# A change to a kernel

A Trainium2 kernel in Tile. Each change is traced through the code before it is run; then its result is given, and at the end why.

## The inputs

From the reference program:

~~~python
D_MODEL = 1024
BATCH = 1
SEQ = 256
DEPTH = 2
DEC_BATCH = 8
DEC_SEQ = 1
PAST_LEN = 1024
PAGE_SIZE = 128
N_A_LAYERS = DEPTH // 2
N_B_LAYERS = DEPTH - N_A_LAYERS
SSM_GROUP = 16
N_SSM_GROUPS = D_MODEL // SSM_GROUP
SSM_STATE = 64
DT_MIN = 1e-3
DT_MAX = 1e-1
DIL_WINDOWS = (128, 512, 2048)
DIL_RATES = (1, 4, 16)
N_DIL = 3
HEADS_PER_GROUP = 8
HEAD_DIM = 64
ATTN_WIDTH = HEADS_PER_GROUP * HEAD_DIM
D_FF = 2816
EPS = 1e-6
NEG = -1e30
kernel_name = 'yoco_s5_dilated_alibi_macaron'
~~~

The reference program's inputs, by name, type and shape:

~~~text
x_prompt: float32 [1, 256, 1024]
x_sample: float32 [8, 1, 1024]
state_ssm_re: float32 [1, 8, 64, 64]
state_ssm_im: float32 [1, 8, 64, 64]
cache_kv_w128: float32 [8, 128, 2, 8, 64]
cache_kv_w512: float32 [8, 512, 2, 8, 64]
cache_kv_w2048: float32 [8, 1024, 2, 8, 64]
norm_ffn1: float32 [2, 1024]
ffn1_w_in: float32 [2, 1024, 5632]
ffn1_w_out: float32 [2, 2816, 1024]
norm_mix: float32 [2, 1024]
norm_ffn2: float32 [2, 1024]
ffn2_w_in: float32 [2, 1024, 5632]
ffn2_w_out: float32 [2, 2816, 1024]
norm_kv: float32 [1024]
norm_final: float32 [1024]
ssm_log_dt: float32 [1, 64]
ssm_lambda_re: float32 [1, 64, 64]
ssm_lambda_im: float32 [1, 64, 64]
ssm_b_re: float32 [1, 64, 64, 16]
ssm_b_im: float32 [1, 64, 64, 16]
ssm_c_re: float32 [1, 64, 16, 64]
ssm_c_im: float32 [1, 64, 16, 64]
ssm_d: float32 [1, 64, 16]
glu_w: float32 [1, 1024, 2048]
glu_b: float32 [1, 2048]
attn_w_q: float32 [1, 1024, 1536]
attn_w_kv: float32 [1024, 3072]
attn_w_o: float32 [1, 512, 1024]
~~~

## The kernel

This version passes the check below. Parts that the changes do not touch are left out, as marked.

~~~python
import contextlib
import math
import numpy as np
import concourse.bass as bass
from concourse import mybir
F32 = mybir.dt.float32
F32R = mybir.dt.float32r
I32 = mybir.dt.int32
AF = mybir.ActivationFunctionType
ALU = mybir.AluOpType
AX = mybir.AxisListType
PSUM = bass.MemoryType.PSUM
P = 128
KC = 8
NPR = 256
NS = 8
N = NPR + NS
HC = 22
# ... lines 19 to 48 stand in the diff
MIRROR_STEPS = 3
LAG_STEPS = 4
PARAM_STEPS = 8
WARM0, WARM1 = 12, 6
NBLK = 4 * (2 * HC * KC + HC * KC) + 16 * KC + 12 * KC + 24 * KC + 8 * 4
def weight_plan():
    plan = []
# ... lines 56 to 70 left out
    for kind, j in KVQ:
        for g in range(3):
            c = 4 * g + j if kind == "q" else 8 * g + (4 if kind == "v" else 0) + j
            plan.append(("attn_w_q" if kind == "q" else "attn_w_kv", 0, [(k, c) for k in range(KC)]))
# ... lines 75 to 78 left out
class Program:
    def __init__(self, tc, I, O):
        self.tc, self.nc, self.I, self.O = tc, tc.nc, I, O
# ... lines 82 to 95 left out
    def name(self, s):
        self.uid += 1
        return f"{s}_{self.uid}"
    def T(self, pool, shape, tag, dt=F32, bufs=1):
        return pool.tile(list(shape), dt, tag=tag, name=self.name(tag), bufs=bufs)
    def bank(self, tag):
        pool, n = self.ps[tag]
        return pool.tile([P, 512], F32, tag=tag, bufs=n, name=self.name(tag))
# ... lines 104 to 107 left out
    def ts(self, out, a, s1, op0, s2=None, op1=None, eng=None):
        e = eng or self.nc.vector
        if op1 is None:
            e.tensor_scalar(out=out, in0=a, scalar1=s1, scalar2=None, op0=op0)
        else:
            e.tensor_scalar(out=out, in0=a, scalar1=s1, scalar2=s2, op0=op0, op1=op1)
    def stt(self, out, a, s, b, op0, op1):
        self.nc.vector.scalar_tensor_tensor(out=out, in0=a, scalar=s, in1=b, op0=op0, op1=op1)
    def tt(self, out, a, b, op, eng=None):
        (eng or self.nc.vector).tensor_tensor(out=out, in0=a, in1=b, op=op)
    def mul(self, out, a, b, eng=None):
        self.tt(out, a, b, ALU.mult, eng)
    def add(self, out, a, b, eng=None):
        self.tt(out, a, b, ALU.add, eng)
    def sub(self, out, a, b, eng=None):
        self.tt(out, a, b, ALU.subtract, eng)
# ... lines 124 to 133 left out
    def high(self):
# ... lines 135 to 138 left out
        if self.plan[n][0] == "attn_w_o":
            x = self.T(self.kv, [P, 2, 1024], "vc", F32R, bufs=4)
            hi, lo = x[:, 0], x[:, 1]
        else:
            hi = self.T(self.wp, [P, 1024], "whi", F32R, bufs=3)
            lo = self.T(self.wp, [P, 1024], "wlo", F32R, bufs=3)
        self.nc.scalar.copy(hi[:, :m], self.raws[n][:, :m])
        self.conv.append([(hi[:, i:i + P], lo[:, i:i + P]) for i in range(0, m, P)])
        self.todo.append((lo[:, :m], self.raws[n][:, :m], hi.bitcast(F32)[:, :m]))
    def low(self, n=None):
        while self.todo and (n is None or n > 0):
            self.sub(*self.todo.pop(0), eng=self.nc.gpsimd if self.lows in self.pool_lows else None)
# ... lines 151 to 166 left out
    def block(self, name, layer, c, acts, k0=0, tag="mm"):
        w = self.slab(name, layer, [(k0 + k, c) for k in range(len(acts))])
        pt = self.bank(tag)
        for k, a in enumerate(acts):
            self.mm3(pt[:, :N], w[k], a, k == 0, k == len(acts) - 1)
        self.high()
        return pt
    def pair(self, specs, acts, tag="mm", between=None, at=0):
        n = len(acts)
        mm = self.nc.tensor.matmul
        ws = [self.slab(name, layer, [(k0 + k, c) for k in range(n)], i) for i, (name, layer, c, k0) in enumerate(specs)]
        pts = [self.bank(tag)[:, :N] for _ in specs]
        for pt, w in zip(pts, ws):
# ... lines 180 to 182 left out
        for pt, w in zip(pts, ws):
# ... lines 184 to 188 left out
            self.high()
# ... lines 190 to 194 left out
    def split(self, pool, tag, src, scale=None, mid=None):
        nc = self.nc
        hi = self.T(pool, [P, N], tag + "h", F32R)
        lo = self.T(pool, [P, N], tag + "l", F32R)
# ... lines 199 to 242 left out
        pt = self.bank("aux")
# ... lines 244 to 252 left out
    def parts(self):
        ss, sq = self.ss
        hi = self.T(self.wk, [P, N], "t1", F32R, bufs=2)
        lo = self.T(self.wk, [P, N], "t2", F32R, bufs=2)
# ... lines 257 to 266 left out
    def hg(self, c, which, tag="hg"):
        g = self.gains[:, which, c:c + 1]
        return self.split(self.act, f"{tag}{c}", self.h[c], g)
    def ffn(self, which, layer, hg, post, norm, filler=iter(()), hurry=False):
# ... lines 271 to 273 left out
        for third, (a, b) in enumerate(THIRDS):
            hid = []
            for i in range(a, b):
                t1 = self.T(self.wk, [P, N], "t1", bufs=2) if r is not None else None
                if i == 0:
# ... lines 279 to 289 left out
                    t1 = self.T(self.wk, [P, N], "t1", bufs=2)
# ... lines 291 to 326 left out
    def build(self):
        tc, nc, I = self.tc, self.nc, self.I
# ... lines 329 to 331 left out
            tc.tile_pool(name="weights", bufs=1) as self.wp,
# ... lines 333 to 336 left out
        ):
# ... lines 338 to 348 left out
            self.ident = self.cp.tile([P, P], F32, name="ident")
            with tc.tile_pool(name="s5", bufs=1) as self.s5:
# ... lines 351 to 366 left out
                hg = []
# ... lines 368 to 374 left out
                def add(a, b):
                    self.add(sq[a], sq[a], sq[b])
# ... lines 377 to 408 left out
                hg = self.s5_mixer(self.banks(some, "ps1", aux=1))
# ... lines 410 to 412 left out
            with tc.tile_pool(name="kvp", bufs=1) as self.kv:
# ... lines 414 to 431 left out
                hg, nxt2 = nxt, []
# ... lines 433 to 437 left out
                hg = self.attention(nxt2, kvt)
# ... lines 439 to 450 left out
    def s5_load(self):
        nc, I, s5 = self.nc, self.I, self.s5
# ... lines 453 to 456 left out
        self.s0 = s5.tile([P, 2, GP, NS], F32, name="s0")
# ... lines 458 to 481 left out
        self.ts(c, c, 1.0, ALU.add, eng=e)
# ... lines 483 to 490 left out
        self.ts(k, k, 12582912.0, ALU.add, eng=e)
# ... lines 492 to 504 left out
    def s5_build(self):
        nc, I, s5 = self.nc, self.I, self.s5
# ... lines 507 to 549 left out
        bank = self.bank("auxq")
# ... lines 551 to 564 left out
        self.ts(self.glub, self.glub, 0.5, ALU.mult, eng=pg)
        fetch(0, "br", "bc")
        for _ in range(PARAM_STEPS):
            yield
        for q in range(4):
            for k in range(4):
                nc.scalar.copy(qr[32 * (3 - k):32 * (3 - k) + 32, :, q], qn[32 * q:32 * q + 32, :, k])
            if q % 2:
                yield
        e = [u, [sm("e") for _ in range(2)]]
        tp = [sm("tp") for _ in range(2)]
# ... lines 576 to 585 left out
        def rotation():
            e_, m = e, 1
            while m < 32:
                n = min(GP, 256 // m)
                for g in range(0, GP, n):
                    gs = slice(g, g + n)
                    big = [self.T(s5, [P, 256], f"P{j}", bufs=1) for j in range(2)]
                    eb = [e_[0][j][:, gs, None].to_broadcast([P, n, m]) for j in range(2)]
# ... lines 594 to 602 left out
            self.ts(rot[1][:, :, 0], e_[0][1], -1.0, ALU.mult, eng=pg)
        rots = rotation()
        ni = self.T(s5, [P, 4, 4, 32], "A", bufs=1)
# ... lines 606 to 608 left out
        hv = ((slice(0, 64), slice(0, 16)), (slice(64, 128), slice(16, 32)))
        spare = self.inj[0][:, 28:32].rearrange("p (o g) q -> p o (g q)", o=2)
        place = {}
        def matrices(c):
            bbz, g0 = bbz2[c % 2], g02[c % 2]
            gs = slice(4 * c, 4 * c + 4)
            br, bc = src["br"], src["bc"]
            tn = [bank[:, 256:].rearrange("p (a b c) -> p a b c", a=4, b=4), self.T(s5, [P, 4, 4, 16], "D1", bufs=1)]
            qb = [qr[:, j, :, gs, None].to_broadcast([P, 4, 4, 16]) for j in range(2)]
            pg.memset(self.Tm[:, gs], 0.0)
            for o, op in enumerate((ALU.subtract, ALU.add)):
                self.mul(tn[0], br[:, o], qb[0])
                self.mul(tn[1], br[:, 1 - o], qb[1])
                nv = ni.rearrange("p g b t -> p b g t")
                for k in range(2):
                    bs = slice(2 * k, 2 * k + 2)
# ... lines 625 to 629 left out
            cr, ci = (bc[:, k, :, None, :].to_broadcast([P, 4, 4, 16]) for k in (2, 3))
            pr, pi, npi = (z[:, gs, 1:5, None].to_broadcast([P, 4, 4, 16]) for z in (ap[0], ap[1], nap))
            for o, (y0, y1) in enumerate(((pr, pi), (npi, pr))):
# ... lines 633 to 638 left out
                self.sub(out, tg[0], tg[1], pg)
# ... lines 640 to 645 left out
            cb = [self.ccs[:, j, None, gs, None].to_broadcast([P, 2, 4, 16]) for j in range(2)]
            for j in range(2):
                self.mul(tb[j], bc[:, 0:2], cb[j], pg)
            for ps_, cs in hv:
                self.sub(bbz[0][ps_, :, cs], tb[0][ps_, 0], tb[1][ps_, 1], pg)
                self.add(bbz[1][ps_, :, cs], tb[0][ps_, 1], tb[1][ps_, 0], pg)
                nc.scalar.copy(g0[0][ps_, :, cs], bc[ps_, 2])
                nc.scalar.mul(g0[1][ps_, :, cs], bc[ps_, 3], -1.0)
# ... lines 654 to 656 left out
        def lags(c):
            bbz, g0 = bbz2[c % 2], g02[c % 2]
            gs = slice(4 * c, 4 * c + 4)
            for o in range(2):
                x = place.pop((c, o))
                for ps_, cs in hv:
                    nc.scalar.copy(self.G[o][ps_, gs, :, cs], x[ps_])
            for _ in range(LAG_STEPS):
                yield
            kp = self.bank("aux")
            for part in range(2):
                for o in range(2):
                    for j in range(4):
# ... lines 670 to 674 left out
                        nc.tensor.matmul(out, bbz[o][:, j], rhs, start=(o == 0), stop=(o == 1),
                                         tile_position=(0, 32 * j))
# ... lines 677 to 681 left out
            for j in range(4):
                for s in range(4):
                    nc.scalar.copy(self.Tm[32 * s:32 * s + 32, c * 4 + j, s:4], ks[32 * j:32 * j + 32, 0:4 - s])
# ... lines 685 to 690 left out
        def spread():
            going = []
            for n in range(5 * KC + LAG_STEPS + 5):
# ... lines 694 to 704 left out
                if n in (5 * KC + 1, 5 * KC + 2):
                    clear(("A", "br")[n - 5 * KC - 1])
                yield
        yield from spread()
        for _ in rots:
# ... lines 710 to 712 left out
        for _ in range(MIRROR_STEPS):
            yield
        nc.scalar.copy(rot[0][:, :, 1:32], rot[0][:, :, 63:32:-1])
        yield
        nc.scalar.mul(rot[1][:, :, 1:32], rot[1][:, :, 63:32:-1], -1.0)
    def s5_up(self, c):
        nc = self.nc
        h, g = self.h[c], self.gains[:, 1, c:c + 1]
# ... lines 721 to 728 stand in the diff
        for j in range(4):
            for s in range(4):
                nc.tensor.matmul(pt[32 * s:32 * s + 32, j * 80:j * 80 + 80], self.ident[:, 32 * j:32 * j + 32],
                                 up[:, s], start=True, stop=True, tile_position=(0, 32 * s))
    def s5_scale(self, c, rr):
        u = self.ur[c] = self.T(self.act, [P, 4, 80], f"hg{c}h")
        self.mul(u, self.selb.pop(c)[:, :320].rearrange("p (a b) -> p a b", b=80),
                 rr[:, None, :].to_broadcast([P, 4, 80]))
    def s5_mixer(self, pool):
        nc, wk, s5 = self.nc, self.wk, self.s5
        pg = nc.gpsimd
        self.selb = {}
        for c in range(4):
            self.s5_sel(c, "mm" if c else "aux")
# ... lines 743 to 750 stand in the diff
                for i, z in enumerate(self.ss):
                    nc.tensor.matmul(out, self.ones.bitcast(F32)[:, 0:32], cols(z, s), start=(i == 0), stop=(i == 1),
                                     tile_position=(0, 32 * s))
        for c in range(4, 8):
            self.s5_up(c)
        self.s5_sel(4, "mm")
# ... lines 757 to 759 left out
        acc, glu, hg = [], [], []
# ... lines 761 to 764 left out
        big = [self.T(s5, [P, GP // 2, NS], f"D{j}", bufs=1) for j in range(2)]
        pg.tensor_copy(big[0][:, 0, 0:1], rr[:, 0:1])
        for gs in (slice(0, 16), slice(16, 32)):
            ab = [self.ap[j][:, gs, 1, None].to_broadcast([P, GP // 2, NS]) for j in range(2)]
            self.cmul([self.fins[:, j, gs] for j in range(2)], [self.s0[:, j, gs] for j in range(2)], ab, big, pg)
        xs = [z[:, 0:8].rearrange("p g q -> p (g q)")[:, :592].rearrange("p (o g m) -> p o g m", o=2, g=4)
# ... lines 771 to 779 left out
        wide = lambda z, gs, n=64: z[:, None, gs].to_broadcast([P, 2, 4, n])
        def stage_m(c):
            gs = slice(4 * c, 4 * c + 4)
            tmp = zb["t"] = self.T(s5, [P, 2, 4, 64], "A")
# ... lines 784 to 791 left out
        def decay(c):
            gs = slice(4 * c, 4 * c + 4)
            nc.scalar.copy(dec[:, :, 1:], self.mag4[:, gs, None].to_broadcast([P, 4, 63]))
        def stage_s(c):
            tmp = zb["t"]
            self.add(wb[:, 0], wb[:, 0], tmp[:, 1])
            self.sub(wb[:, 1], wb[:, 1], tmp[:, 0])
            z = zb[c] = self.T(s5, [P, 2, 4, 64], "br")
            flat = lambda x: x.rearrange("p a b -> p (a b)")
            for o in range(2):
                nc.vector.tensor_tensor_scan(out=flat(z[:, o]), data0=flat(dec), data1=flat(wb[:, o]), initial=0.0,
                                             op0=ALU.mult, op1=ALU.add)
            if c < KC - 1:
                decay(c + 1)
        def stage_x(c):
            z = zb.pop(c)
            gs = slice(4 * c, 4 * c + 4)
            x = xs[c % 2]
# ... lines 810 to 815 left out
            nc.scalar.copy(x[:, :, :, 0:8], self.s0[:, :, gs])
            xv = x[:, :, :, 9:73]
            self.mul(xv, z, wide(rot[0], gs), e)
# ... lines 819 to 824 left out
            self.sub(xv[:, 0], xv[:, 0], q[1], e)
            self.add(xv[:, 1], xv[:, 1], q[0], e)
        def last(c):
            nc.scalar.copy(self.fin[:, :, 4 * c:4 * c + 4], xs[c % 2][:, :, :, 72])
        def stage_y(c):
            x, u = xs[c % 2], self.ur[c]
            yp = self.bank("aux")
            for s in range(4):
                c0 = 0 if s == 0 else 8
                d0 = 0 if s == 0 else 8 + 64 * s
                for k in range(3):
                    for j in range(4):
# ... lines 837 to 841 left out
                        nc.tensor.matmul(yp[32 * j:32 * j + 32, d0:72 + 64 * s], w, a,
                                         start=(k == 0), stop=(k == 2), tile_position=(0, 32 * j))
            y = yp[:, :N]
            nc.scalar.activation(y, y, AF.Gelu_apprx_tanh)
            hi, lo = (self.T(self.act, [P, N], f"hid{c}{z}", F32R) for z in "hl")
            nc.scalar.copy(hi, y)
            return y, hi, lo
        def stage_g(c, i):
            if i == 0:
                if c == 0:
                    glu.extend(self.bank("mm") for _ in range(2 * NB))
# ... lines 853 to 856 left out
            if i == 2 * NB - 1 and c % 2:
                self.high()
        def gate(o, pv, pz):
            t1 = self.T(wk, [P, N], "t1", bufs=2)
            t2 = self.T(wk, [P, N], "t2", bufs=2)
            nc.scalar.activation(t2, pz[:, :N], AF.Tanh, bias=self.glub[:, 8 + o:9 + o], scale=0.5)
            nc.scalar.activation(t1, pv[:, :N], AF.Identity, bias=self.glub[:, o:o + 1], scale=0.5)
# ... lines 864 to 872 stand in the diff
                self.low()
            self.flush()
        decay(0)
        for _ in range(WARM1):
            nc.tensor.matmul(vb[:, 0, :P], self.ones.bitcast(F32), self.ones.bitcast(F32), start=True, stop=True)
        self.s5_scale(0, rr)
# ... lines 879 to 883 left out
        for t in range(KC + 2):
# ... lines 885 to 894 left out
            if t >= 2:
                y, hi, lo = parts.pop(t - 2)
                self.sub(lo, y, hi.bitcast(F32))
                acc.append((hi, lo))
# ... lines 899 to 908 left out
        nc.sync.dma_start(self.O["sp"], self.fin)
        nc.sync.dma_start(self.O["ss"], self.fins)
# ... lines 911 to 913 left out
        p2 = [self.bank("aux")]
# ... lines 915 to 919 left out
        self.high()
        self.mm3(p2[0][:, :N], w[7], acc[7], False, True)
        t1 = gate(1, glu[2], glu[3])
        self.high()
        out(0, *t0)
        p2.append(self.block(*specs(2)[1], acc))
        out(1, *t1)
        out(2, *gate(2, *p2))
        for o in range(3, KC):
            ps = [self.block(*s, acc) for s in specs(o)]
            self.low(1)
            out(o, *gate(o, *ps))
# ... lines 932 to 938 stand in the diff
        self.dmask = kv.tile([P, 8, 64], F32, name="dmask")
        nc.sync.dma_start(self.dmask, I["dmask"])
        self.sel = kv.tile([P, 4], F32, name="sel")
        nc.sync.dma_start(self.sel, I["sel"])
        self.SS = [kv.tile([P, 323], F32, name=f"SS{q}") for q in range(2)]
        self.vs = kv.tile([P, 4, 3, NS], F32, name="vs")
        self.pn = kv.tile([P, 4, 3, NS], F32, name="pn")
        self.pr = kv.tile([P, 2, 3, 4], F32, name="pr")
# ... lines 947 to 949 left out
        self.load_k(0)
        self.v2 = None
        for q in range(2):
            for i in range(3):
                if q == 0 or i != 1:
                    self.load_v(q, i)
    def fetch(self, n):
        for _ in range(min(n, len(self.loads))):
            self.loads.pop(0)()
    def load_k(self, j):
        def load(q, g):
            t = self.T(self.kv, [P, 4, NKEY[g]], f"kc{g}", bufs=2)
# ... lines 962 to 966 left out
    def load_v(self, q, i):
        def load(b):
            if b == 0:
                if i < 2 or q == 0:
                    v = self.T(self.kv, [P, 4, 512], "vc", bufs=4)
# ... lines 972 to 977 left out
    def kvq(self, kind, g, j, acts, t, mid):
        nc, kv = self.nc, self.kv
        if kind == "q":
            pt = self.block("attn_w_q", 0, 4 * g + j, acts)
            x = self.T(self.act, [P, N], f"hid{4 + g}{'hl'[j % 2]}")
            self.stt(x, pt[:, :N], 0.125, self.rq, ALU.mult, ALU.mult)
            t[kind, g] = x
            mid()
            self.low()
# ... lines 987 to 1012 stand in the diff
        nc.gpsimd.memset(qb, 0.0)
# ... lines 1014 to 1023 stand in the diff
        for g, c0 in enumerate((0, 194, 129)):
            kc = self.kc.pop((j, q, g))
            for b in range(4):
                nc.tensor.matmul(pt[32 * b:32 * b + 32, c0:c0 + NKEY[g]], t["qb"][:, g, 4 * q + b], kc[:, b],
                                 start=True, stop=True, tile_position=(0, 32 * b))
        self.add(self.SS[q], self.sbias if j == 0 else self.SS[q], pt[:, :323])
    def exps(self, *ss):
        nc, kv = self.nc, self.kv
        ms = [self.T(kv, [P, 1], "m", bufs=4) for _ in ss]
        ls = [self.T(kv, [P, 1], "l", bufs=4) for _ in ss]
        for s, m, l in zip(ss, ms, ls):
            nc.vector.tensor_reduce(out=m, in_=s, axis=AX.X, op=ALU.max, negate=True)
            nc.scalar.activation(s, s, AF.Exp, bias=m, accum_out=l)
        return ls
    def scale(self, ss, ls):
# ... lines 1039 to 1101 stand in the diff
        self.sl = self.exps(*self.SS)
    def sample_norms(self):
        self.scale(self.SS, self.sl)
    def sample_turn(self, q):
        nc = self.nc
        z = self.bank("aux")
        ps_ = slice(64 * q, 64 * q + 64)
        for i, (c0, n) in enumerate(self.TILES):
            if i == 2:
                c0, n = c0 - 64 * q, n + 64 * q
            nc.tensor.transpose(z[:n, i * P:(i + 1) * P], self.SS[q][:, c0:c0 + n], self.ident)
        pT = self.T(self.kv, [P, 384], "spT", bufs=2)
        nc.scalar.copy(pT[:, 0:256], z[:, 0:256])
        nc.scalar.copy(pT[ps_, 256:384], z[ps_, 256:384])
        self.spT[q] = pT
    def sample_new(self):
        nc = self.nc
        for q in range(2):
            for g, c in enumerate(self.NEW):
                self.ts(self.pr[:, q, g], self.sel, self.SS[q][:, c:c + 1], ALU.mult)
        z = self.bank("aux")
# ... lines 1123 to 1126 left out
        for q in range(2):
            nc.scalar.copy(self.pn[:, :, :, 4 * q:4 * q + 4], zv[:, :, q].rearrange("p j (g b) -> p j g b", g=3))
    def sample_values(self, q):
        nc, kv = self.nc, self.kv
        o = self.bank("aux")
        for i, (c0, n) in enumerate(self.TILES):
            r0 = 64 * q if i == 2 else 0
            for b in range(4):
                nc.tensor.matmul(o[32 * b:32 * b + 32, :],
                                 self.spT[q][r0:r0 + n, i * P + 32 * b:i * P + 32 * b + 32], self.vc[q, i][:, b],
                                 start=(i == 0), stop=(i == 2), tile_position=(r0, 32 * b))
        om = self.om[q] = self.T(kv, [P, 4, NKEY[0]], "kc0", bufs=2).rearrange(
            "p a b -> p (a b)")[:, :512].rearrange("p (a b) -> p a b", b=64)
        self.mul(om, o.rearrange("p (a b) -> p a b", b=64), self.dmask)
    def sample_out(self, *js):
        nc, kv = self.nc, self.kv
        if js[0] == 0:
            z = self.bank("aux")
            zv = z[:, :32].rearrange("p (j b) -> p j b", b=NS)
# ... lines 1146 to 1148 left out
                                     self.om[q][:, 2 * j:2 * j + 2].rearrange("p a b -> p (a b)"),
                                     self.sel, start=True, stop=True)
            self.mo = self.T(kv, [P, 4, NS], "mo")
            nc.scalar.copy(self.mo, zv)
        a = slice(js[0], js[-1] + 1)
        self.mul(self.pn[:, a], self.pn[:, a], self.vs[:, a])
        for g in range(3):
# ... lines 1156 to 1163 stand in the diff
                   for j in range(4)]
        self.om, self.spT = {}, {}
        self.parts()
        t = [{} for _ in range(4)]
        parts = list(PARTS)
        def due(n):
            while parts and parts[0][0] <= n:
                part, *a = parts.pop(0)[1:]
                if part in ("scores", "probs", "norms", "turn", "tokens", "values", "sample_q", "sample_scores"):
# ... lines 1173 to 1175 left out
        for kind, j in KVQ:
            for g in range(3):
                self.kvq(kind, g, j, hq if kind == "q" else hkv, t[j], lambda: due(n + 0.5))
# ... lines 1179 to 1181 left out
            if (kind, j) == ("k", 0):
                self.rq = self.norm("r")
        hg = []
        ws, pts = [], []
        for o in range(WO):
# ... lines 1187 to 1189 left out
            pts.append(self.bank("mm" if o < 4 else "aux"))
# ... lines 1191 to 1193 left out
        for o in range(KC):
# ... lines 1195 to 1197 left out
            else:
                if o % 2 == 0:
                    w = self.slab("attn_w_o", 0, [(k, o + i) for i in range(2) for k in range(4)])
                pt = self.bank("mm")
                for k in range(4):
                    self.mm3(pt[:, :N], w[4 * (o % 2) + k], self.mg[k], k == 0, k == 3)
            self.add(self.h[o], self.h[o], pt[:, :N])
            self.flush()
            hg.append(self.hg(o, 6))
            self.square(o, ("sq", "t1", "t2")[o % 3])
            if o == KC - 1:
                self.flush()
            self.low()
# ... lines 1211 to 1226 stand in the diff
        sb[:, h, 0:128] = -sl[0] * (128 - np.arange(128))
        sb[:, h, 130:194] = -sl[2] * 16 * (64 - np.arange(64))
        sb[:, h, 195:323] = -sl[1] * 4 * (128 - np.arange(128))
    dm = np.zeros((4, 32, 8))
    dm[:, np.arange(8), np.arange(8)] = 1.0
    sel = np.zeros((4, 32, 4))
    for b in range(4):
        sel[b, :, b] = 1.0
    f = lambda a: np.ascontiguousarray(a.astype(np.float32))
    return {"bias": f(bias), "sbias": f(sb.reshape(P, 323)), "dmask": f(np.repeat(dm.reshape(P, 8, 1), 64, 2)),
            "sel": f(sel.reshape(P, 4)), "ident": np.eye(P, dtype=np.float32)}
def _pair(a):
    a = a.reshape((GP, 2, 64) + a.shape[2:])
    a = np.moveaxis(a, 0, 2)
    return a.reshape((P, GP) + a.shape[3:])
# ... lines 1242 to 1248 stand in the diff
    ldt = np.broadcast_to(v["ssm_log_dt"][0][:, None], (64, 64))
    A["ssm"] = np.stack([_pair(v["ssm_lambda_re"][0]), _pair(v["ssm_lambda_im"][0]), _pair(ldt)], 1)
    A["glub"] = v["glu_b"][0].reshape(16, P).T
    A["s0"] = np.stack([_pair(v[f"state_ssm_{z}"][0].transpose(1, 2, 0)) for z in ("re", "im")], 1)
    bc = [_pair(v["ssm_b_re"][0]), _pair(v["ssm_b_im"][0]),
          _pair(v["ssm_c_re"][0].transpose(0, 2, 1)), _pair(v["ssm_c_im"][0].transpose(0, 2, 1))]
    A["bc"] = np.stack(bc, 1).reshape(P, 4, KC, 4, 16).transpose(2, 0, 1, 3, 4)
    br = np.stack(bc[:2], 0).reshape(2, 4, 32, KC, 4, 16).transpose(3, 2, 0, 1, 4, 5)
    A["br"] = np.tile(br, (1, 4, 1, 1, 1, 1))
    dd = np.zeros((4, 32, KC, 32), np.float32)
    d = v["ssm_d"][0].reshape(KC, 4, 32)
    dd[:, np.arange(32), :, np.arange(32)] = d.transpose(2, 1, 0)
    A["dd"] = dd.reshape(P, KC, 32)
    caches = [v["cache_kv_w128"], v["cache_kv_w512"][:, ::4], v["cache_kv_w2048"][:, ::16]]
    for n, c in enumerate(caches):
        n_k = c.shape[1]
        k = c[:, :, 0].reshape(2, 4, n_k, 4, P)
        kc = np.zeros((4, 2, P, 4, n_k + 1), np.float32)
        o = 0 if n == 0 else 1
        kc[..., o:o + n_k] = k.transpose(3, 0, 4, 1, 2)
        A[f"kc{n}"] = kc
        A[f"vc{n}"] = c[:, :, 1].reshape(8, n_k, 512).transpose(1, 0, 2)
    return {k: np.ascontiguousarray(a) for k, a in A.items()}
_OUT = {"y": (P, KC, N), "kv": (24, P, N), "sp": (P, 2, GP), "ss": (P, 2, GP, NS)}
def kernel(**inputs):
# ... lines 1274 to 1276 left out
    v = {k: np.asarray(a) for k, a in inputs.items()}
    arrays = _arrays(v)
    nc = bacc.Bacc("TRN2", target_bir_lowering=False, num_devices=1)
    I = {k: nc.dram_tensor(f"in_{k}", a.shape, mybir.dt.from_np(a.dtype), kind="ExternalInput").ap()
         for k, a in arrays.items()}
    I["w"] = nc.dram_tensor("in_w", (NBLK * P * P,), F32, kind="ExternalInput").ap()
    O = {k: nc.dram_tensor(f"out_{k}", s, F32, kind="ExternalOutput").ap() for k, s in _OUT.items()}
    with tile.TileContext(nc) as tc:
        prog = Program(tc, I, O)
        prog.build()
    assert prog.woff == NBLK, (prog.woff, NBLK)
    w = np.empty((NBLK * P * P,), np.float32)
    off = 0
    for name, layer, blocks in prog.plan:
        m = v[name] if name == "attn_w_kv" else v[name][layer]
        n = len(blocks)
        dst = w[off:off + n * P * P].reshape(P, n, P)
        for i, (k, c) in enumerate(blocks):
            dst[:, i] = m[k * P:(k + 1) * P, c * P:(c + 1) * P]
        off += n * P * P
    arrays["w"] = w
# ... lines 1298 to 1303 stand in the diff
    sp = [unpair(r["out_sp"][:, k])[None, None] for k in range(2)]
    ss = [unpair(r["out_ss"][:, k]).transpose(2, 0, 1)[None] for k in range(2)]
    c = np.ascontiguousarray
    return (c(y[None, :NPR]), c(y[NPR:, None]), c(sp[0]), c(sp[1]),
            c(kv[0][None, 128:NPR]), c(kv[1][None, :NPR]), c(kv[2][None, :NPR]),
            c(ss[0]), c(ss[1]),
            c(kv[0][NPR:, None]), c(kv[1][NPR:, None]), c(kv[2][NPR:, None]))
~~~

## The check

Each version is built for the chip and then run in the instruction-level simulator with its race detector on. The run must end, and the outputs must be finite and agree with the reference within bounds. A version can fail by a data race, a semaphore race, a deadlock, NaN or inf, wrong values, a read of memory that it has not written, or a refusal by the build. The simulator fills memory that was never written with NaN and refuses most reads of bytes that still belong to an earlier tile. Tile gives a tile its slot at its first write; tiles of one tag take their slots in the order in which the code first writes them, while other ready work may be reordered; a deadlock over slots is found when the kernel is built.

## Change 1, to the kernel above

~~~diff
--- before.py
+++ after.py
@@ -19,30 +19,30 @@
 GP = 32
 EPS = 1e-6
 DIL = (1, 4, 16)
+ORDER = np.concatenate([np.arange(NPR, N), np.arange(NPR).reshape(-1, 4).T.ravel()])
 NCACHE = (128, 128, 64)
 NKEY = (129, 129, 65)
 THIRDS = ((0, 8), (8, 15), (15, 22))
 KVQ = (('k', 0), ('q', 0), ('k', 1), ('q', 1), ('q', 2), ('k', 2), ('k', 3), ('q', 3), ('v', 0), ('v', 1), ('v', 2), ('v', 3))
-PARTS = ((5.5, 'scores', 0, 1), (5.5, 'sample_q', 0), (6, 'scores', 0, 0), (6.5, 'probs', 0, 0), (7.5, 'norms', 0, 0),
-         (8, 'probs', 0, 1), (8, 'sample_scores', 0, 1), (8, 'sample_scores', 0, 0), (8.5, 'turn', 0, 0, 0),
-         (9, 'turn', 0, 0, 2), (9, 'load_k', 1), (10, 'norms', 0, 1), (10.5, 'turn', 0, 1, 0), (10.5, 'turn', 0, 0, 1),
-         (11.5, 'scores', 1, 0), (12, 'probs', 1, 0), (12, 'turn', 0, 1, 2), (12.5, 'norms', 1, 0), (13, 'turn', 0, 1, 1),
-         (13.5, 'scores', 1, 1), (13.5, 'probs', 1, 1), (13.5, 'sample_q', 1), (14, 'sample_scores', 1, 0),
-         (14, 'sample_scores', 1, 1), (14, 'load_k', 2), (15, 'norms', 1, 1), (15.5, 'turn', 1, 1, 0),
-         (15.5, 'turn', 1, 1, 1), (15.5, 'turn', 1, 0, 0), (16.5, 'turn', 1, 0, 2), (17.5, 'turn', 1, 1, 2),
-         (18, 'scores', 2, 1), (18.5, 'probs', 2, 1), (18.5, 'sample_q', 2), (19, 'turn', 1, 0, 1), (19.5, 'scores', 2, 0),
-         (20, 'sample_scores', 2, 1), (20, 'norms', 2, 1), (20, 'sample_scores', 2, 0), (20.5, 'load_k', 3),
-         (21, 'probs', 2, 0), (23, 'norms', 2, 0), (24, 'turn', 2, 0, 0), (24, 'turn', 2, 0, 1), (24, 'sample_q', 3),
-         (24.5, 'turn', 2, 0, 2), (24.5, 'scores', 3, 0), (25, 'sample_scores', 3, 1), (25, 'probs', 3, 0),
-         (25, 'sample_scores', 3, 0), (25, 'turn', 2, 1, 0), (26, 'turn', 2, 1, 1), (26, 'turn', 2, 1, 2),
-         (26, 'scores', 3, 1), (26, 'probs', 3, 1), (26, 'tokens', 0, 0), (26.5, 'tokens', 0, 1), (27, 'norms', 3, 0),
-         (27.5, 'tokens', 0, 2), (27.5, 'sample_probs'), (28, 'sample_norms'), (28, 'values', 0), (28.5, 'tokens', 1, 0),
-         (28.5, 'turn', 3, 0, 0), (28.5, 'sample_turn', 0), (28.5, 'turn', 3, 0, 2), (29, 'sample_new'),
-         (29.5, 'sample_turn', 1), (29.5, 'sample_values', 0), (30, 'tokens', 1, 1), (30, 'load_v', 1, 1),
-         (30.5, 'tokens', 1, 2), (31, 'norms', 3, 1), (31.5, 'turn', 3, 1, 0), (31.5, 'high'), (31.5, 'turn', 3, 0, 1),
-         (32, 'turn', 3, 1, 1), (32, 'tokens', 2, 0), (32.5, 'values', 1), (33, 'sample_values', 1), (33, 'tokens', 2, 2),
-         (33.5, 'tokens', 2, 1), (33.5, 'high'), (34, 'high'), (34.5, 'sample_out', 0, 1, 2), (34.5, 'tokens', 3, 0),
-         (35, 'values', 2), (36, 'high'), (36.5, 'tokens', 3, 1), (37, 'turn', 3, 1, 2), (37.5, 'sample_out', 3),
+PARTS = ((5.5, 'sample_q', 0), (5.5, 'scores', 0, 0), (6, 'scores', 0, 1), (6.5, 'probs', 0, 0), (7, 'probs', 0, 1),
+         (7.5, 'norms', 0, 0), (8, 'sample_scores', 0, 1), (8, 'sample_scores', 0, 0), (8.5, 'norms', 0, 1),
+         (9, 'turn', 0, 0, 0), (9, 'load_k', 1), (9.5, 'turn', 0, 0, 1), (10, 'turn', 0, 1, 0), (10.5, 'turn', 0, 1, 1),
+         (11.5, 'scores', 1, 0), (12, 'scores', 1, 1), (12.5, 'probs', 1, 0), (13, 'probs', 1, 1), (13.5, 'sample_q', 1),
+         (13.5, 'norms', 1, 0), (14, 'sample_scores', 1, 0), (14, 'sample_scores', 1, 1), (14, 'load_k', 2),
+         (14.5, 'norms', 1, 1), (15, 'turn', 1, 0, 0), (15.5, 'turn', 1, 0, 1), (16, 'turn', 1, 1, 0),
+         (16.5, 'turn', 1, 1, 1), (18, 'scores', 2, 0), (18.5, 'scores', 2, 1), (18.5, 'sample_q', 2),
+         (19, 'probs', 2, 0), (19.5, 'probs', 2, 1), (20, 'sample_scores', 2, 1), (20, 'norms', 2, 0),
+         (20, 'sample_scores', 2, 0), (20.5, 'load_k', 3), (21, 'norms', 2, 1), (21.5, 'turn', 2, 0, 0),
+         (22, 'turn', 2, 0, 1), (22.5, 'turn', 2, 1, 0), (23, 'turn', 2, 1, 1), (24, 'sample_q', 3),
+         (24, 'scores', 3, 0), (24.5, 'scores', 3, 1), (25, 'sample_scores', 3, 1), (25, 'sample_scores', 3, 0),
+         (25, 'probs', 3, 0), (25.5, 'probs', 3, 1), (26, 'tokens', 0, 0), (26, 'norms', 3, 0), (26.5, 'norms', 3, 1),
+         (27, 'sample_probs'), (27, 'turn', 3, 0, 0), (27.5, 'tokens', 0, 1), (27.5, 'tokens', 0, 2),
+         (28, 'sample_norms'), (28, 'values', 0), (28.5, 'turn', 3, 0, 1), (28.5, 'tokens', 1, 0),
+         (29, 'sample_turn', 0), (29, 'sample_new'), (29.5, 'sample_turn', 1), (29.5, 'sample_values', 0),
+         (30, 'turn', 3, 1, 0), (30, 'load_v', 1, 1), (30.5, 'tokens', 1, 1), (31, 'tokens', 1, 2),
+         (31.5, 'turn', 3, 1, 1), (31.5, 'high'), (32, 'values', 1), (32, 'tokens', 2, 0), (33, 'sample_values', 1),
+         (33.5, 'tokens', 2, 1), (33.5, 'high'), (34, 'tokens', 2, 2), (34, 'high'), (34.5, 'sample_out', 0, 1, 2),
+         (34.5, 'tokens', 3, 0), (35, 'values', 2), (36, 'high'), (36.5, 'tokens', 3, 1), (37.5, 'sample_out', 3),
          (37.5, 'tokens', 3, 2), (38, 'values', 3))
 WO = 3
 POOL_LOWS = (2, 3, 5, 6, 7, 8, 9, 12, 14, 17, 22, 23, 25, 28, 29, 30, 31, 33, 36, 37, 39, 40, 42)
@@ -721,8 +721,8 @@
         up = self.upk[c % 4]
         e = (lambda out, x: nc.scalar.activation(out, x, AF.Copy, scale=g)) if c > 3 else (
             lambda out, x: self.ts(out, x, g, ALU.mult))
-        e(up[:, :, 8:72], h[:, :NPR].rearrange("p (m s) -> p s m", s=4))
-        e(up.rearrange("p s (a b) -> p (s a) b", b=8)[:, 0::39], h[:, None, NPR:].to_broadcast([P, 2, NS]))
+        e(up[:, :, 8:72], h[:, NS:].rearrange("p (s m) -> p s m", s=4))
+        e(up.rearrange("p s (a b) -> p (s a) b", b=8)[:, 0::39], h[:, None, :NS].to_broadcast([P, 2, NS]))
     def s5_sel(self, c, tag):
         nc, up = self.nc, self.upk[c % 4]
         pt = self.selb[c] = self.bank(tag)
@@ -743,8 +743,8 @@
         vb = pool.tile([P, 2, 512], F32, tag="vv", bufs=1, name="auxv")
         wb = pool.tile([P, 2, 4, 64], F32, tag="ww", bufs=1, name="auxw")
         pt = wb.rearrange("p a b c -> p (a b c)")
-        prompt = lambda z, s: z[:, :NPR].rearrange("p (m s) -> p s m", s=4)[:, s]
-        sample = lambda z, s: z[:, None, NPR:].to_broadcast([P, 2, NS])
+        prompt = lambda z, s: z[:, NS + 64 * s:NS + 64 * s + 64]
+        sample = lambda z, s: z[:, None, :NS].to_broadcast([P, 2, NS])
         for s in range(4):
             x = pt[32 * s:32 * s + 32]
             for out, cols in ((x[:, 8:72], prompt), (x[:, :80].rearrange("p (a b) -> p a b", b=8)[:, 0::9], sample)):
@@ -864,9 +864,7 @@
             return t1, t2
         def out(o, t1, t2):
             self.stt(t1, t2, 1.0, t1, ALU.add, ALU.mult)
-            h = self.h[o][:, :NPR].rearrange("p (m s) -> p m s", s=4)
-            self.add(h, h, t1[:, NS:].rearrange("p (s m) -> p m s", s=4))
-            self.add(self.h[o][:, NPR:], self.h[o][:, NPR:], t1[:, :NS])
+            self.add(self.h[o], self.h[o], t1)
             self.square(o)
             hg.append(self.hg(o, 2))
             if o < KC - 1:
@@ -932,7 +930,7 @@
         return hg
     def attn_load(self):
         nc, I, kv = self.nc, self.I, self.kv
-        self.bias = kv.tile([P, 1152], F32, name="bias")
+        self.bias = kv.tile([P, 2, 384], F32, name="bias")
         nc.sync.dma_start(self.bias, I["bias"])
         self.sbias = kv.tile([P, 323], F32, name="sbias")
         nc.sync.dma_start(self.sbias, I["sbias"])
@@ -987,26 +985,35 @@
             return
         b = 8 * g + (4 if kind == "v" else 0) + j
         pt = self.block("attn_w_kv", 0, b, acts)
-        if kind == "v":
-            x = self.T(self.act, [P, N], f"hid7{'hl'[g % 2]}")
+        out = self.O["kv"][b]
+        if kind == "k":
+            x = t[kind, g] = self.T(kv, [P, N], f"k{g}", bufs=2)
+            self.mul(x, pt[:, :N], self.rkv)
+            nc.sync.dma_start(out, x)
+        elif g == 0:
+            x = t[kind, 0] = self.T(self.act, [P, N], f"hid7{'hl'[j % 2]}")
+            self.mul(x, pt[:, :N], self.rkv)
+            nc.sync.dma_start(out, x)
+            nc.gpsimd.tensor_copy(self.vs[:, j, 0], x[:, :NS])
         else:
-            x = self.T(kv, [P, N], f"k{g}", bufs=2)
-        self.mul(x, pt[:, :N], self.rkv)
-        nc.sync.dma_start(self.O["kv"][b], x)
-        t[kind, g] = x
-        if kind == "v":
-            nc.gpsimd.tensor_copy(self.vs[:, j, g], x[:, NPR:])
+            if g == 1:
+                t[kind, 1] = self.T(kv, [P, 4, 2, 64], "xv", bufs=2)
+            x, xs = t[kind, 1][:, :, g - 1], self.vs[:, j, g]
+            self.mul(x, pt[:, NS:N].rearrange("p (s m) -> p s m", s=4), self.rkv[:, NS:].rearrange("p (s m) -> p s m", s=4))
+            self.mul(xs, pt[:, :NS], self.rkv[:, :NS])
+            nc.sync.dma_start(out[:, NS:].rearrange("p (s m) -> p s m", s=4), x)
+            nc.sync.dma_start(out[:, :NS], xs)
         mid()
         self.low()
-    def tokens(self, j, g, t):
+    def tokens(self, j, i, t):
         nc = self.nc
-        x = t["v", g]
-        vt = self.T(self.kv, [P, 2, P], f"vt{g}", bufs=2)
+        vt = t["vt", i] = self.T(self.kv, [P, 2, P], f"vt{i}", bufs=2)
         z = self.bank("aux")
         for k in range(2):
-            nc.tensor.transpose(z[:, k * P:(k + 1) * P], x[:, k * P:(k + 1) * P], self.ident)
+            x = t["v", 0][:, NS + k * P:NS + (k + 1) * P] if i == 0 else (
+                t["v", 1][:, 2 * i - 2 + k].rearrange("p g m -> p (g m)"))
+            nc.tensor.transpose(z[:, k * P:(k + 1) * P], x, self.ident)
         nc.scalar.copy(vt, z[:, :256].rearrange("p (a b) -> p a b", b=P))
-        t["vt", g] = vt
     def sample_q(self, j, t):
         nc, kv = self.nc, self.kv
         qb = t["qb"] = self.T(kv, [P, 3, NS, 32], "qb")
@@ -1014,10 +1021,10 @@
         for g in range(3):
             for k in range(2):
                 ps_ = slice(64 * k, 64 * k + 64)
-                nc.gpsimd.tensor_copy(qb[ps_, g, :, 2 * j + k], t["q", g][ps_, NPR:])
+                nc.gpsimd.tensor_copy(qb[ps_, g, :, 2 * j + k], t["q", g][ps_, :NS])
             for q in range(2):
                 nc.gpsimd.tensor_copy(self.kc[j, q, g][:, :, 128 if g == 0 else 0],
-                                      t["k", g][:, NPR + 4 * q:NPR + 4 * q + 4])
+                                      t["k", g][:, 4 * q:4 * q + 4])
     def sample_scores(self, j, q, t):
         nc = self.nc
         pt = self.bank("aux")
@@ -1039,63 +1046,55 @@
         for s, l in zip(ss, ls):
             self.nc.vector.reciprocal(l, l)
             self.nc.scalar.activation(s, s, AF.Copy, scale=l)
-    def scores(self, j, k, t):
+    def scores(self, j, i, t):
         nc, kv = self.nc, self.kv
-        ps_ = slice(64 * k, 64 * k + 64)
-        sl = 2.0 ** (-(2 * j + k) / 3.0)
-        b0, b1, b2 = (self.bank("aux") for _ in range(3))
-        dst = ((b0, 0), (b0, 256), (b1, 0))
-        for g in range(3):
-            kt, qt = t["k", g], t["q", g]
-            z, o = dst[g]
-            nc.tensor.matmul(z[:, o:o + 256], qt[ps_, 128:256], kt[ps_, 0:256], start=True, stop=True)
-            nc.tensor.matmul(b2[:, g * P:(g + 1) * P], qt[ps_, 0:128], kt[ps_, 0:128], start=True, stop=True)
-        s1 = self.T(kv, [P, 768], "S1", bufs=2)
-        s0 = self.T(kv, [P, 384], "S0", bufs=2)
-        self.stt(s1[:, 0:512], self.bias[:, 0:512], sl, b0[:, :512], ALU.mult, ALU.add)
-        self.stt(s1[:, 512:768], self.bias[:, 512:768], sl, b1[:, :256], ALU.mult, ALU.add)
-        self.stt(s0, self.bias[:, 768:1152], sl, b2[:, :384], ALU.mult, ALU.add)
-        t["p", k] = s1, s0
+        if i == 0:
+            t["p"] = [self.T(kv, [P, 2, 384], "S", bufs=3) for _ in range(2)]
+        zs = [self.bank("aux") for _ in range(2)]
+        q0 = NS + 128 * i
+        for k, z in enumerate(zs):
+            ps_ = slice(64 * k, 64 * k + 64)
+            nc.tensor.matmul(z[:, 0:256], t["q", 0][ps_, q0:q0 + 128], t["k", 0][ps_, NS:], start=True, stop=True)
+        for g in (1, 2):
+            for s in range(2):
+                for k, z in enumerate(zs):
+                    ps_, c = slice(64 * k, 64 * k + 64), slice(q0 + 64 * s, q0 + 64 * s + 64)
+                    nc.tensor.matmul(z[64 * s:64 * s + 64, 192 + 64 * g:256 + 64 * g], t["q", g][ps_, c],
+                                     t["k", g][ps_, c], start=True, stop=True, tile_position=(64 * k, 64 * s))
+        for k, z in enumerate(zs):
+            self.stt(t["p"][k][:, i], self.bias[:, i], 2.0 ** (-(2 * j + k) / 3.0), z[:, :384], ALU.mult, ALU.add)
     def probs(self, j, k, t):
+        t["p", k] = [t["p"][k][:, i] for i in range(2)]
         t["l", k] = self.exps(*t["p", k])
     def norms(self, j, k, t):
         self.scale(t["p", k], t["l", k])
-    def turn(self, j, k, g, t):
+    def turn(self, j, k, i, t):
         nc = self.nc
-        s1, s0 = t["p", k]
-        if j == 2:
-            if k == 0:
-                t["b", g] = self.T(self.act, [P, 2, P], f"hg{6 + g // 2}{'hl'[g % 2]}")
-            pt = self.T(self.act, [P, 2 * P], f"hg{2 * k + g // 2}{'hl'[g % 2]}"), t["b", g][:, k]
-        else:
-            if g == 0:
-                t["pt", k] = self.T(self.kv, [P, 3, 384], "PT", bufs=4)
-            pt = t["pt", k][:, g, 0:256], t["pt", k][:, g, 256:384]
+        if i == 0:
+            t["pt", k] = self.T(self.kv, [P, 3, 2, P], "PT", bufs=6)
         z = self.bank("aux")
-        nc.tensor.transpose(z[:, 0:128], s0[:, g * P:(g + 1) * P], self.ident)
-        for kk in range(2):
-            nc.tensor.transpose(z[:, 128 + kk * P:256 + kk * P],
-                                s1[:, g * 256 + kk * P:g * 256 + (kk + 1) * P], self.ident)
-        copy = nc.vector.tensor_copy if g == 1 else nc.scalar.copy
-        if j == 2:
-            for x, c in zip(pt, (slice(0, 256), slice(256, 384))):
-                copy(x, z[:, c])
-        else:
-            copy(t["pt", k][:, g], z[:, :384])
-        t["pt", k, g] = pt
+        for c in range(3):
+            nc.tensor.transpose(z[:, c * P:(c + 1) * P], t["p", k][i][:, c * P:(c + 1) * P], self.ident)
+        copy = nc.vector.tensor_copy if i == 1 else nc.scalar.copy
+        copy(t["pt", k][:, :, i], z[:, :384].rearrange("p (a b) -> p a b", b=P))
     def values(self, j, t):
         nc = self.nc
         z = self.bank("aux")
-        for g in range(3):
-            for kk in range(2):
-                for k in range(2):
-                    nc.tensor.matmul(z[64 * k:64 * k + 64, kk * P:256], t["vt", g][:, kk, 64 * k:64 * k + 64],
-                                     t["pt", k, g][kk],
-                                     start=(g == 0 and kk == 0), stop=(g == 2 and kk == 1),
-                                     tile_position=(0, 64 * k))
+        for c in range(2):
+            for k in range(2):
+                hs = slice(64 * k, 64 * k + 64)
+                nc.tensor.matmul(z[hs, 0:256], t["vt", 0][:, c, hs],
+                                 t["pt", k][:, c].rearrange("p a b -> p (a b)"),
+                                 start=(c == 0), stop=False, tile_position=(0, 64 * k))
+        for s in range(4):
+            for k in range(2):
+                hs, c = slice(64 * k, 64 * k + 64), 64 * (s % 2)
+                nc.tensor.matmul(z[hs, 64 * s:64 * s + 64], t["vt", 1 + s // 2][:, s % 2, hs],
+                                 t["pt", k][:, 2, s // 2, c:c + 64], start=False, stop=True,
+                                 tile_position=(0, 64 * k))
         hi, lo = self.mg[j]
-        nc.scalar.copy(hi[:, :NPR], z[:, :NPR])
-        self.sub(lo[:, :NPR], z[:, :NPR], hi.bitcast(F32)[:, :NPR])
+        nc.scalar.copy(hi[:, NS:], z[:, :NPR])
+        self.sub(lo[:, NS:], z[:, :NPR], hi.bitcast(F32)[:, NS:])
     TILES = ((0, 128), (195, 128), (130, 64))
     NEW = (128, 194, 129)
     def sample_probs(self):
@@ -1156,8 +1155,8 @@
             self.add(self.mo[:, a], self.mo[:, a], self.pn[:, a, g])
         for j in js:
             hi, lo = self.mg[j]
-            nc.scalar.copy(hi[:, NPR:], self.mo[:, j])
-            self.sub(lo[:, NPR:], self.mo[:, j], hi.bitcast(F32)[:, NPR:])
+            nc.scalar.copy(hi[:, :NS], self.mo[:, j])
+            self.sub(lo[:, :NS], self.mo[:, j], hi.bitcast(F32)[:, :NS])
     def attention(self, hq, hkv):
         nc = self.nc
         self.mg = [(self.T(self.act, [P, N], f"hid{j}h", F32R), self.T(self.act, [P, N], f"hid{j}l", F32R))
@@ -1211,16 +1210,17 @@
         return hg
 def _tables():
     neg = -1e30
-    i = np.arange(256)
-    bias = np.zeros((P, 1152), np.float64)
-    full = np.zeros((3, 256, 256))
+    i = ORDER[NS:]
+    bias = np.zeros((P, 2, 384), np.float64)
     for g in range(3):
         slope = 2.0 ** (-8.0 * (8 * g + 1) / 24.0)
         diff = i[:, None] - i[None, :]
         ok = (diff >= 0) & (diff % DIL[g] == 0) & (diff <= (128, 512, 2048)[g])
-        full[g] = np.where(ok, -slope * diff, neg)
-        bias[:, g * 256:(g + 1) * 256] = full[g][128:]
-        bias[:, 768 + g * 128:768 + (g + 1) * 128] = full[g][:128, :128]
+        full = np.where(ok, -slope * diff, neg)
+        for s in range(4):
+            q = slice(64 * s, 64 * s + 64)
+            c = slice(0, 256) if g == 0 else slice(192 + 64 * g, 256 + 64 * g)
+            bias[64 * (s % 2):64 * (s % 2) + 64, s // 2, c] = full[q, :] if g == 0 else full[q, q]
     sb = np.zeros((4, 32, 323))
     for h in range(8):
         sl = [2.0 ** (-8.0 * (8 * g + h + 1) / 24.0) for g in range(3)]
@@ -1242,7 +1242,7 @@
 def _arrays(v):
     A = dict(_tables())
     x = np.concatenate([v["x_prompt"][0], v["x_sample"][:, 0]], 0)
-    A["x"] = x.T.reshape(KC, P, N).transpose(1, 0, 2)
+    A["x"] = x[ORDER].T.reshape(KC, P, N).transpose(1, 0, 2)
     g = [v["norm_ffn1"][0], v["norm_mix"][0], v["norm_ffn2"][0], v["norm_ffn1"][1], v["norm_kv"],
          v["norm_mix"][1], v["norm_ffn2"][1], v["norm_final"]]
     A["gains"] = np.stack(g).reshape(8, KC, P).transpose(2, 0, 1)
@@ -1298,6 +1298,8 @@
     r = run_bass_kernel_spmd(nc, [{f"in_{k}": a for k, a in arrays.items()}], core_ids=[0]).results[0]
     y = r["out_y"].transpose(2, 1, 0).reshape(N, KC * P)
     kv = r["out_kv"].reshape(3, 2, 4 * P, N).transpose(0, 3, 1, 2).reshape(3, N, 2, 8, 64)
+    back = np.argsort(ORDER)
+    y, kv = y[back], kv[:, back]
     def unpair(a):
         a = a.reshape((2, 64, GP) + a.shape[2:])
         return np.moveaxis(a, 2, 0).reshape((64, 64) + a.shape[3:])
~~~

### Trace

1. The diff, in order.
 - `ORDER` is new. `PARTS` is rescheduled.
 - `s5_up`, the mixer's `prompt`/`sample` and `out` change their column indices.
 - `bias` goes from 1152 to [2, 384] floats.
 - `kvq` splits the v path and adds tag `xv` (2 slots).
 - `tokens`, `sample_q`, `scores`, `turn` and `values` are rewritten, with tags `S` (3 slots) and `PT` (6 slots) and `aux` banks. `S1`/`S0` and the j == 2 borrowing of `hg` tags disappear.
 - `sample_out`, `_tables`, `x[ORDER]` and the host-side `back` change.

2. Order. `np.arange(NPR).reshape(-1, 4).T.ravel()` puts token 4m+s at 64s+m, after the 8 samples. So column 8 holds token 0, column 9 token 4, column 72 token 1, column 263 token 255. On the way out, `back = np.argsort(ORDER)` gives for each token its column, and `y[back], kv[:, back]` undoes it. This closes.

3. S5. `h[:, NS:].rearrange("p (s m) -> p s m", s=4)` feeds `up[:, :, 8:72]` with phase s, the set the old (m s) view selected. Statistics for s=3 read columns 200..263, also phase 3. `stage_y` writes s=0 to 0:72 (samples, then phase 0) and s=3 to 200:264. Hence `t1` is already in the new column order, and `self.add(self.h[o], self.h[o], t1)` lines up for all 264 columns.

4. Scores. For i=0, `q0` = 8. Per head, one matmul covers columns 0:256 of bank k. Then g=1 writes 256:320 and g=2 writes 320:384, on partitions 64s..64s+63. Does a later `start=True` damage earlier results? The Trainium skill's PSUM page says that it clears written bits over bank × quadrants, not data, and nothing accumulates here afterwards. Row tiles: bank k only sees rows 64k, and the two heads have separate banks, so the collision between different row tiles in one bank does not occur. The `stt` reads `z[:, :384]`, and every partition and column of it has been written.

5. Mask. `i = ORDER[NS:]` gives true positions for rows and columns. For g=0 all 256 keys are present. For g=1 and g=2 only equal residues mod 4 can pass `diff % DIL[g] == 0`, so same-phase 64-key blocks lose nothing. The bias row 64*(s%2), block s//2 matches query row 64s of block i=s//2. Every row has its diagonal, so the maximum is finite. The joint softmax runs over 384 columns, one call per block, and `m`/`l` take 2 of 4 slots per `probs`. At most two `probs` precede their `norms`, so four slots suffice.

6. Turn and values. Chunk c of the row is transposed to `t["pt", k][:, c, i]`. Chunk 2 has g=1 keys on partitions 0..63 and g=2 keys on 64..127. In `tokens`, `t["v", 1][:, 2 * i - 2 + k]` flattened as (g m) transposes to the same partition order; s=3 uses `vt` 2, half 1, which is phase 2*2-2+1 = 3. The c=0 matmul starts all 256 columns of its 64 partitions, c=1 adds, and the four 64-column matmuls with `start=False` add where bits are set. The two k halves are in different quadrants, so neither start clears the other's bits.

7. New v path. For g=1 and g=2 the `mul` reads one PSUM operand and `rkv` from SBUF into `[P, 4, 64]`, legal for VectorE. Samples go straight to `self.vs[:, j, g]`, whose reader `sample_out` comes later. The two DMAs to `out` cover disjoint columns, 8:264 and 0:8. GpSimd copies only from the SBUF tile `x`, never from `pt`. Each `vs` element is written once.

8. Producer times. `mid` gives n+0.5 for block n. Blocks of v0 are 24..26, and `tokens 0,1` at 27.5 follows; v1 ends at 29 and its `tokens` 1 runs at 30.5; v2 ends at 32 against 33.5; v3 at 35 against 36.5. Scores 0, 1, 2, 3 run at 5.5, 11.5, 18, 24 after q/k blocks ending at 5, 11, 17, 23. All producers come first.

9. Slots of `S`. j=1's tiles start at 11.5, and j=0's last turn is at 10.5. j=2 starts at 18 after 16.5, j=3 at 24 after 23. For `xv`, v2's tile at n=31 follows `tokens 0,2` at 27.5, and v3's at 34 follows 31. `vt0` for j=2 at 32 follows `values 0` at 28. `hid7h` for j=2 at 30 follows `tokens 0,0` at 26. These close.

10. Slots of `PT`. First writes come at 9, 10, 15, 16, 21.5, 22.5, then 27 for (3,0). Six slots are full, and the first is released by `values 0` at 28, after the seventh first write. Is this a cycle? The copy of `turn 3,0,0` waits for `values 0`. That needs `tokens 0,0`, `tokens 0,1`, `tokens 0,2`, the turns of j=0 and `aux` banks, and no PT write of j=3. The waiting turn holds one `aux` bank; the old `scores` held three live at once and passed, so tokens and values still have banks. Blocked work does not stop other ready work from being scheduled, so `values 0` goes ahead and frees the slot. The eighth write at 30 follows `values 0`. It costs a delay, not a cycle.

11. Samples. `sample_q` reads `:NS` and `4q:4q+4`, `sample_out` writes `hi[:, :NS]`, `values` writes `hi[:, NS:]`: all 264 columns of `mg` are written. `sample_probs` at 27 follows `sample_scores` 3 at 25, and `load_k`, `load_v` and the `high` entries keep their times.

12. Space. `S` 9 KiB replaces 9, `PT` 18 KiB replaces 18, `xv` adds 4096 bytes, bias saves 1536: growth of 2560 bytes per partition. The total cannot be formed from the printed lines.

13. Weighing. No fault was followed to a failure. The riskiest new access is the seventh `PT` write at 27 ahead of `values 0`; it is closed by the independence of `values 0` from it and by reordering of ready work. The small space growth remains the other uncertainty. The forecast is a pass.

Verdict before the run: it passes the check (chance of passing: 77 in 100).

### Result

The version deadlocked.

~~~text
DeadlockException: Deadlock detected!
Tile PT_1675_11102 (needed by I-11107, InstTensorCopy from kernel.py::1079) is waiting for a slot of tag 'PT' of pool 'kvp' (bufs=6); all of that tag's slots are held by PT_1493_10092, PT_1503_10140, PT_1554_10424, PT_1564_10473, PT_1617_10788, PT_1627_10836.
Tile wraw_1685_11151 (needed by I-11152, InstDMACopy from kernel.py::131) is waiting for a slot of tag 'wraw' of pool 'weights' (bufs=3); all of that tag's slots are held by wraw_1649_10964, wraw_1664_11044, wraw_1670_11092.
If the tiles on a line above must be live at the same time, raise bufs= for their tag or give some of them another tag.
  line 1284, in kernel: with tile.TileContext(nc) as tc:
~~~

## Trying a fix

The first line of the message says that a `PT` copy in `turn` lacks a slot: six of `bufs=6` are held. In `PARTS` the first writes come at 9, 10, 15, 16, 21.5 and 22.5, for both heads of j = 0, 1, 2; the seventh is `turn 3,0,0` at 27. The oldest pair is last read by `values 0` at 28, later in the code. Step 10 saw this order but trusted reordering to rescue it, and it did not. The second line is `wraw`, with all three slots held. Likely its conversions, and the ScalarE copies of `tokens` that `values 0` needs, stand behind the blocked copy. The new schedule entry sets it off. The repair must put the release first; a seventh slot would cost 3 KiB of unknown room.

~~~diff
--- before.py
+++ after.py
@@ -37,6 +37,6 @@
          (24, 'scores', 3, 0), (24.5, 'scores', 3, 1), (25, 'sample_scores', 3, 1), (25, 'sample_scores', 3, 0),
          (25, 'probs', 3, 0), (25.5, 'probs', 3, 1), (26, 'tokens', 0, 0), (26, 'norms', 3, 0), (26.5, 'norms', 3, 1),
-         (27, 'sample_probs'), (27, 'turn', 3, 0, 0), (27.5, 'tokens', 0, 1), (27.5, 'tokens', 0, 2),
-         (28, 'sample_norms'), (28, 'values', 0), (28.5, 'turn', 3, 0, 1), (28.5, 'tokens', 1, 0),
+         (27, 'sample_probs'), (27.5, 'tokens', 0, 1), (27.5, 'tokens', 0, 2),
+         (28, 'sample_norms'), (28, 'values', 0), (28, 'turn', 3, 0, 0), (28.5, 'turn', 3, 0, 1), (28.5, 'tokens', 1, 0),
          (29, 'sample_turn', 0), (29, 'sample_new'), (29.5, 'sample_turn', 1), (29.5, 'sample_values', 0),
          (30, 'turn', 3, 1, 0), (30, 'load_v', 1, 1), (30.5, 'tokens', 1, 1), (31, 'tokens', 1, 2),
~~~

`values 0` reads both `PT` tiles of j = 0, so two slots are released in the code before the seventh write at 28 and the eighth at 30. `turn 3,0,0` still follows `norms 3,0` and precedes `turn 3,0,1`. No tile grows. Recounted, `S`, `xv`, `vt`, `k` and `m`/`l` release before reuse. The unprinted `aux` count, the space total and values never yet run remain the risks; a pass is likelier. Chance of passing: 83 in 100.

The patched version stopped with an error in the simulator.

~~~text
RuntimeError: I-11158: start=False matmul into aux_1684_11151 outside an open accumulation group in that PSUM bank (none started, already stopped, or the data belongs to another group): missing start=True?
~~~

### A second try, on top of the first

The run shows that the first fault is gone: the build ends, and a second fault that the deadlock hid now shows, in `values`. Counting from the bank's 11151, one number per matmul, the `c` loop takes 11152 to 11155 and s = 0 takes 11156 and 11157, so I-11158 is s = 1, k = 0. The change gives every matmul of the `s` loop `start=False, stop=True`. So 11156 has already stopped the group of that half, though its columns differ. The old code stopped each half once, on columns 128:256, and read all 256; its k = 0 stop left k = 1 open. The repair must stop each half only at s = 3. New starts would overwrite the sums instead of adding. No other printed chain stops early.

~~~diff
--- before.py
+++ after.py
@@ -1091,5 +1091,5 @@
                 hs, c = slice(64 * k, 64 * k + 64), 64 * (s % 2)
                 nc.tensor.matmul(z[hs, 64 * s:64 * s + 64], t["vt", 1 + s // 2][:, s % 2, hs],
-                                 t["pt", k][:, 2, s // 2, c:c + 64], start=False, stop=True,
+                                 t["pt", k][:, 2, s // 2, c:c + 64], start=False, stop=(s == 3),
                                  tile_position=(0, 64 * k))
         hi, lo = self.mg[j]
~~~

Each half now has one start at c = 0, five additions and a stop in the sixth matmul, at s = 3. The Trainium skill's PSUM page says that the stop flag changes nothing on hardware, so sums are unaffected. The final stop covers only 64 columns, but the old narrow stop passed the same way. Later parts and the numerical comparison have not yet been seen to pass; the recount of orders and masks favours a pass. Chance of passing: 87 in 100.

The patched version passed the check.

The run confirms that both edits together pass the simulator. The move alone let the build end but not the simulated run, the `stop` edit was not run alone, and nothing was run on a chip. Moving the turn cures the deadlock and gives up its place ahead of `values 0`. The `stop` edit only quiets the check: the flag has no effect on hardware, so the sums there would be the same without the edit. The first try's link through `wraw` and ScalarE was marked likely, rests partly on left-out lines, and stays unshown.

## Why change 1 failed

Two rules decide. By the stated check, tiles of one tag are first written in code order, and other ready work may be reordered, though here likely not what stands behind the blocked copy on its engine. Here the release hung on `values 0`, written after the seventh write that needs the slot, and reordering did not bring it forward. The old `PARTS` put this turn after `values 0`, and its j = 2 turns used other tags, so four slots sufficed.

The second message gives the other: in the simulator, for this kernel's matmuls, `start=False` needs an open group, and a stop closes it even for other columns of the same half. The old `stop=(g == 2 and kk == 1)` came last.

On a chip. The build stops while the instructions are being ordered, so no program exists and nothing reaches a chip.

The trace in hindsight. Step 10 went wrong. It counted the seven first writes correctly and asked the right question, then closed it with "Blocked work does not stop other ready work from being scheduled, so `values 0` goes ahead and frees the slot." That assumed, without a line behind it, that everything `values 0` needs could overtake the blocked copy. The step weighed `aux` banks, but not the engine that the copies of `turn 3,0,0`, `tokens` and `high` share, nor `wraw`. Step 13 repeated the error by calling this access closed.

Step 6 was incomplete. It followed the starts and the written bits, which explain the sums, but passed over `stop=True` on all four 64-column matmuls of each half. The printed lines showed that a matmul with `start=False` comes after a stop in the same half of the bank.

To carry over. When a change alters a schedule of tile uses and a tag's `bufs`, count first writes in code order against the slots and place the last reader of the oldest tile ahead of the write that needs its slot. A claim that reordering will rescue a late release needs every producer that reader waits on, and its engine, checked. In an accumulation chain, check the stops as well as the starts: put the stop on the last matmul of the group, even where the matmuls cover different columns.
